# A change to a kernel

A Trainium2 kernel in raw Bass. Each change is traced through the code before it is run; then its result is given, and at the end why.

## The inputs

From the reference program:

~~~python
D_MODEL = 2048
BATCH = 1
SEQ = 256
DEPTH = 1
N_MIXERS = 2
GM_WIDTH = D_MODEL
GM_GROUPS = 8
GM_GROUP_DIM = GM_WIDTH // GM_GROUPS
GM_CHUNK = 128
NSA_HEAD_DIM = 128
NSA_HEADS = D_MODEL // NSA_HEAD_DIM
NSA_KV_HEADS = 4
NSA_GQA = NSA_HEADS // NSA_KV_HEADS
CMP_LEN = 32
CMP_STRIDE = 16
SEL_BLK = 64
SEL_TOPN = 16
SEL_LOCAL = 2
WINDOW = 512
Q_BLK = 128
FORCE = 1.0e4
NSA_Q_DIM = NSA_HEADS * NSA_HEAD_DIM
NSA_KV_DIM = NSA_KV_HEADS * NSA_HEAD_DIM
NSA_IN_DIM = NSA_Q_DIM + 6 * NSA_KV_DIM + 3 * NSA_HEADS
N_GROUPS = 4
EXP_PER_GROUP = 8
N_EXPERTS = N_GROUPS * EXP_PER_GROUP
TOP_K = 2
D_EXPERT = 512
MOE_BLK = 256
EPS = 1e-6
NEG = -1e30
kernel_name = "hybrid_gmlp_nsa_hmoe"
_drawn_inputs = setup_inputs
def setup_inputs(seed: int = 0) -> dict:
    key = jax.random.key(seed)
    keys = list(jax.random.split(key, 32))
    def nrm(shape, scale):
        return jax.random.normal(keys.pop(), shape, jnp.float32) * scale
    n_a = (DEPTH + N_MIXERS - 1) // N_MIXERS
    n_b = DEPTH // N_MIXERS
    Dh = NSA_HEAD_DIM
    return {
        "x": nrm((BATCH, SEQ, D_MODEL), 1.0),
        "norm_mix": 1.0 + nrm((DEPTH, D_MODEL), 0.02),
        "norm_ffn": 1.0 + nrm((DEPTH, D_MODEL), 0.02),
        "norm_final": 1.0 + nrm((D_MODEL,), 0.02),
        "a_w_in": nrm((n_a, D_MODEL, 2 * GM_WIDTH), D_MODEL ** -0.5),
        "a_ln_g": 1.0 + nrm((n_a, GM_WIDTH), 0.02),
        "a_ln_b": nrm((n_a, GM_WIDTH), 0.02),
        "a_w_s": nrm((n_a, GM_GROUPS, GM_CHUNK, GM_CHUNK), GM_CHUNK ** -0.5),
        "a_b_s": 1.0 + nrm((n_a, GM_GROUPS, GM_CHUNK), 0.02),
        "a_w_out": nrm((n_a, GM_WIDTH, D_MODEL), GM_WIDTH ** -0.5),
        "b_w_in": nrm((n_b, D_MODEL, NSA_IN_DIM), D_MODEL ** -0.5),
        "b_ck_pe": nrm((n_b, CMP_LEN, Dh), 0.1),
        "b_ck_w1": nrm((n_b, CMP_LEN * Dh, Dh), (CMP_LEN * Dh) ** -0.5),
        "b_ck_w2": nrm((n_b, Dh, Dh), Dh ** -0.5),
        "b_cv_pe": nrm((n_b, CMP_LEN, Dh), 0.1),
        "b_cv_w1": nrm((n_b, CMP_LEN * Dh, Dh), (CMP_LEN * Dh) ** -0.5),
        "b_cv_w2": nrm((n_b, Dh, Dh), Dh ** -0.5),
        "b_w_out": nrm((n_b, NSA_Q_DIM, D_MODEL), NSA_Q_DIM ** -0.5),
        "r_w_group": nrm((DEPTH, D_MODEL, N_GROUPS), D_MODEL ** -0.5),
        "r_b_group": nrm((DEPTH, N_GROUPS), 0.01),
        "r_w_exp": nrm((DEPTH, D_MODEL, N_EXPERTS), D_MODEL ** -0.5),
        "r_b_exp": nrm((DEPTH, N_EXPERTS), 0.01),
        "e_w_gate": nrm((DEPTH, N_EXPERTS, D_MODEL, D_EXPERT), D_MODEL ** -0.5),
        "e_w_up": nrm((DEPTH, N_EXPERTS, D_MODEL, D_EXPERT), D_MODEL ** -0.5),
        "e_w_down": nrm((DEPTH, N_EXPERTS, D_EXPERT, D_MODEL), D_EXPERT ** -0.5),
    }
def setup_inputs(seed=0):
    import zlib
    import numpy as np
    out = dict(_drawn_inputs(seed))
    spreads = {}
    factors = {'norm_final': 7.455,
     'a_ln_g': 20.812,
     'a_ln_b': 18.211,
     'a_b_s': 10.853,
     'r_b_group': 20.909,
     'r_b_exp': 16.46,
     'norm_ffn': 6.285}
    for name, (base, spread) in spreads.items():
        noise = np.random.default_rng([zlib.crc32(name.encode()), seed]).standard_normal(out[name].shape)
        drawn = base * np.exp(spread * noise) if base else spread * noise
        out[name] = jnp.asarray(drawn.astype(out[name].dtype))
    for name, factor in factors.items():
        out[name] = (out[name] * factor).astype(out[name].dtype)
    return out
~~~

## The kernel

This version passes the check below. Parts that the changes do not touch are left out, as marked.

~~~python
from contextlib import ExitStack
import concourse.bass as bass
from concourse import mybir
F32 = mybir.dt.float32
F32R = mybir.dt.float32r
I32 = mybir.dt.int32
BF16 = mybir.dt.bfloat16
ALU = mybir.AluOpType
ACT = mybir.ActivationFunctionType
AX_X = mybir.AxisListType.X
P = 128
EPS = 1e-6
CAP = 32
BIG = 1.0e30
def hybrid_layer(nc, x, norm_mix, norm_ffn, norm_final, w_in, ln_g, ln_b, w_s, b_s, w_out,
                 r_w_group, r_b_group, r_w_exp, r_b_exp, e_gate, e_up, e_down, out):
    _, T, D = x.shape
    NT = T // P
    KD = D // P
    NBLK = 512
    NB = D // NBLK
    GRP = w_s.shape[1]
    GD = D // GRP
    NGRP = r_w_group.shape[2]
    NEXP = r_w_exp.shape[2]
    EPG = NEXP // NGRP
    NR = NGRP + NEXP
    FE = e_gate.shape[3]
    FT = FE // P
    NC = 12
    KC = 4
    NDBL = 6
    HC = 8
    NQ = P // CAP
    MAXP = T // CAP
    assert (NT, KD, NB, FT, NQ, GD, NGRP * EPG) == (2, 16, 4, 4, 4, 256, NEXP)
    with ExitStack() as ctx:
        def sem(name):
            return ctx.enter_context(nc.semaphore(name))
        def sb(name, shape, dt=F32, stack=ctx):
            return stack.enter_context(nc.sbuf_tensor(name, shape, dt))
        ring = sb("ring", [P, NC, 2048])
        h = sb("h", [P, NT, D])
        v = sb("v", [P, NT, D])
        ident = sb("ident", [P, P])
        iota_cap = sb("iota_cap", [P, CAP])
        before = sb("before", [P, P], BF16)
        ones_bf = sb("ones_bf", [P, P], BF16)
        ones = sb("ones", [P, P])
        w_router = sb("w_router", [P, KD, NR])
        b_router = sb("b_router", [P, NR])
        col_rows = sb("col_rows", [2 * KD + GRP, P])
        cols_T = sb("cols_T", [P, 2 * KD + GRP])
        g_mix, g_ffn, bias_s = cols_T[:, 0:KD], cols_T[:, KD:2 * KD], cols_T[:, 2 * KD:2 * KD + GRP]
        v_stats = sb("v_stats", [P, NT, NB, 6])
        v_mean_var = sb("v_mean_var", [P, NT, 2])
        rows = sb("rows", [P, 12, NT])
        sumsq_h = sb("sumsq_h", [P, NT, NB])
        sumsq_o = sb("sumsq_o", [P, NT, NB])
        eps_col = sb("eps_col", [P, 1])
        iota_e = sb("iota_e", [P, NT, NEXP])
        mask = sb("mask", [P, NT, NEXP], BF16)
        rank_of = sb("rank_of", [P, NT, NEXP])
# ... lines 64 to 68 left out
        rstd_x, rms_x, ssq_x, rstd_v, std_v = (rows[:, i, :] for i in range(5))
        rstd_h, rms_h, ssq_h, rstd_o, rms_o, ssq_o = (rows[:, i, :] for i in range(5, 11))
        with ExitStack() as mixer:
            xT_hi = sb("xT_hi", [P, KD, T], F32R, mixer)
            xT_lo = sb("xT_lo", [P, KD, T], F32R, mixer)
            w_raw = sb("w_raw", [P, 4, 2, NBLK], F32, mixer)
            w_hi = sb("w_hi", [P, 2, 2, NBLK], F32R, mixer)
            w_lo = sb("w_lo", [P, 2, 2, NBLK], F32R, mixer)
            u = sb("u", [P, 2, NT, NBLK], F32, mixer)
            h_T = u[:, 0, :, :].rearrange("p a (b t) -> p (a b) t", t=T)
            square = u[:, 1, :, :]
        acc = sb("acc", [P, NT, D])
        late = sb("late", [P, 4, 2048])
        y = sb("y", [P, D])
        xeT = sb("xeT", [P, KC, NQ, CAP])
        gu = sb("gu", [P, 256])
        silu_g = sb("silu_g", [P, 2, 2 * CAP])
        hT = sb("hT", [P, 2, 2 * CAP])
        scatT = sb("scatT", [P, NT, P])
        scatT_x = sb("scatT_x", [CAP, NT, P])
        scat = sb("scat", [P, NT, P])
        scat_x = sb("scat_x", [P, NT, CAP])
        sel = sb("sel", [P, NT, CAP])
        iota_pass = sb("iota_pass", [P, CAP])
        with ExitStack() as router:
            lg = sb("lg", [P, NT, NR], F32, router)
            rt = sb("rt", [P, 12, NT, NEXP], F32, router)
            rc = sb("rc", [P, 8, NT], F32, router)
            rx = sb("rx", [P, 4, NEXP], F32, router)
        y_x = sb("y_x", [CAP, D])
        xe = w_router[:, :, :].rearrange("p k n -> p (k n)")[:, 0:NBLK]
        g_final = ring[:, 0, :]
        ws_raw = ring[:, 9, 0:GRP * P].rearrange("p (g s) -> p g s", g=GRP)
        ws_T = ring[:, 9, GRP * P:2 * GRP * P].rearrange("p (g s) -> p g s", g=GRP)
        g_ln, b_ln = ring[:, 10, :], ring[:, 11, :]
        bank = [ctx.enter_context(nc.psum_tensor(f"bank{i}", [P, NBLK], F32)) for i in range(8)]
        Z = [[bank[0], bank[1]], [bank[2], bank[3]]]
        X = bank[4:8]
        L = bank[6:8]
        R = bank[4]
        COUNTS = slice(128, 128 + NEXP)
        O = bank[0:4]
        XE, GU, TR, Y = bank[4], bank[5], bank[6], bank[7]
        x_in = [sem(f"x_in{q}") for q in range(NB)]
        raw_in = [sem(f"raw_in{s}") for s in range(4)]
        chunk_in = [sem(f"chunk_in{c}") for c in range(NC)]
        chunk_in_odd = [sem(f"chunk_in_odd{c}") for c in range(NDBL)]
        cols_in, cols_ps, cols_done = sem("cols_in"), sem("cols_ps"), sem("cols_done")
        ws_in, router_in, ln_in, final_in = sem("ws_in"), sem("router_in"), sem("ln_in"), sem("final_in")
        consts, ws_masked = sem("consts"), sem("ws_masked")
        xt_ps, xt_hi, xt_lo = sem("xt_ps"), sem("xt_hi"), sem("xt_lo")
        hi_done, lo_done, w_used = sem("hi_done"), sem("lo_done"), sem("w_used")
        v_ready, u_ready, y_done = sem("v_ready"), sem("u_ready"), sem("y_done")
        ln_step, ln_done, var_done, std_done = sem("ln_step"), sem("ln_done"), sem("var_done"), sem("std_done")
        wst_ps, wst_done = sem("wst_ps"), sem("wst_done")
        sv_ps, sv_done = sem("sv_ps"), sem("sv_done")
        yt_ps, yt_hi, yt_lo = sem("yt_ps"), sem("yt_hi"), sem("yt_lo")
        sumsq_x_done, rms_x_done, rstd_x_done = sem("sumsq_x_done"), sem("rms_x_done"), sem("rstd_x_done")
        h_done, sumsq_h_done = sem("h_done"), sem("sumsq_h_done")
        ht_ps, ht_act, ht_dve = sem("ht_ps"), sem("ht_act"), sem("ht_dve")
        router_w_ready, count_f_ready = sem("router_w_ready"), sem("count_f_ready")
        ssq_h_done, rms_h_done = sem("ssq_h_done"), sem("rms_h_done")
        logits_ps, mask_done, ranks_ps, exp_in, exp_done = (
            sem("logits_ps"), sem("mask_done"), sem("ranks_ps"), sem("exp_in"), sem("exp_done"))
        r_step, counts_ready, extra_ready, p_step = (
            sem("r_step"), sem("counts_ready"), sem("extra_ready"), sem("p_step"))
        acc_init, iota_moved = sem("acc_init"), sem("iota_moved")
        extras_over = sem("extras_over")
        chunk_used, no_more_passes = sem("chunk_used"), sem("no_more_passes")
        out_ready_act, acc_g_done = sem("out_ready_act"), sem("acc_g_done")
        ssq_o_done, ssq_o_sum, rms_o_done, rstd_o_done, out_ready, out_stored = (
            sem("ssq_o_done"), sem("ssq_o_sum"), sem("rms_o_done"), sem("rstd_o_done"), sem("out_ready"), sem("out_stored"))
        class PassSems:
            def __init__(self, s):
                self.sel = sem(f"sel_ready{s}")
                self.xe_ps = sem(f"xe_ps{s}")
                self.xe = sem(f"xe_ready{s}")
                self.xeT_ps = sem(f"xeT_ps{s}")
                self.xeT = sem(f"xeT_ready{s}")
                self.gu_ps = sem(f"gu_ps{s}")
                self.gu = sem(f"gu_ready{s}")
                self.tr_ps = sem(f"tr_ps{s}")
                self.silu = sem(f"silu_ready{s}")
                self.hT = sem(f"hT_ready{s}")
                self.y_ps = sem(f"y_ps{s}")
                self.y = sem(f"y_ready{s}")
                self.scat_ps = sem(f"scat_ps{s}")
                self.scatT = sem(f"scatT_ready{s}")
                self.scattered = sem(f"scattered{s}")
                self.o_free = sem(f"o_free{s}")
        first, extra = PassSems(""), PassSems("_x")
        def adds_done(n_scatters):
            return n_scatters * NT * NB + NB
        def w_in_half(col, hc):
            return w_in[0, hc * 2 * P:(hc + 1) * 2 * P, bass.ds(col, NBLK)].rearrange("(j p) n -> p j n", p=P)
        def w_out_half(col, hc):
            return w_out[0, hc * 2 * P:(hc + 1) * 2 * P, col:col + NBLK].rearrange("(j p) n -> p j n", p=P)
        def expert_chunk(e, c):
            if c < 8:
                w, k = (e_gate, e_up)[c % 2], c // 2
                return w[0, e, k * KC * P:(k + 1) * KC * P, :].rearrange("(j p) n -> p j n", p=P)
            return e_down[0, e, (c - 8) * P:(c - 7) * P, :]
        def slot_of(c, odd):
            if odd and c < NDBL:
                return v[:, c, :] if c < NT else late[:, c - NT, :]
            return ring[:, c, :]
        def load_chunk(sp, e, c, odd):
            dst = slot_of(c, odd)
            if c < 8:
                dst = dst.rearrange("p (j n) -> p j n", j=KC)
            sp.dma_start(dst, expert_chunk(e, c)).then_inc((chunk_in_odd if odd and c < NDBL else chunk_in)[c], 16)
        def wait_chunk(pe, c, g, q):
            if c >= NDBL:
                pe.wait_ge(chunk_in[c], 16 * (NQ * g + q + 1))
            else:
                pe.wait_ge((chunk_in, chunk_in_odd)[q % 2][c], 16 * (NQ // 2 * g + q // 2 + 1))
        def experts(eng, run_pass, scatter, after_extra, at_start=None, before_extra=None):
            with eng.Fori(0, NEXP // NQ) as g:
                for q in range(NQ):
                    e = NQ * g + q
                    count = eng.value_load(count_i[0:1, bass.ds(e, 1)], min_val=0, max_val=T)
                    if at_start is not None:
                        with eng.If(count <= CAP):
                            at_start()
                        with eng.Else():
                            eng.nop()
                    run_pass(first, e, q, e, g)
                    with eng.If(count > CAP):
                        eng.wait_ge(extra_ready, 1)
                        eng.wait_ge(first.y, e + 1)
                        eng.wait_ge(first.o_free, NT * NB * g + NB)
                        n_extra = eng.value_load(extra_i[0:1, bass.ds(e, 1)], min_val=1, max_val=MAXP - 1)
                        n_before = eng.value_load(extra_before_i[0:1, bass.ds(e, 1)], min_val=0,
                                                  max_val=T * 2 // CAP)
                        if before_extra is not None:
                            before_extra()
                        with eng.Fori(0, n_extra) as i:
                            run_pass(extra, n_before + i, q, e, g)
                            scatter(extra, n_before + i)
                        eng.wait_ge(extra.o_free, adds_done(n_before + n_extra))
                        after_extra()
                    with eng.Else():
                        eng.nop()
                scatter(first, g)
        block = ctx.enter_context(nc.Block())
        @block.sync
        def _(sp):
            def load_half(src, n, hc, fresh=False):
                if not fresh:
                    sp.wait_ge(lo_done, HC * n + hc - 3)
                sp.dma_start(w_raw[:, hc % 4, :, :], src).then_inc(raw_in[hc % 4], 16)
            for q in range(NB):
                cols = slice(q * NBLK, (q + 1) * NBLK)
                sp.dma_start(h[:, :, cols], x[0, :, cols].rearrange("(t p) d -> p t d", p=P)).then_inc(x_in[q], 16)
                load_half(w_in_half(D, q), 0, q, fresh=True)
            for n in range(2 * NB):
                col = D + n * NBLK if n < NB else (n - NB) * NBLK
                for hc in range(4 if n == 0 else 0, HC):
                    load_half(w_in_half(col, hc), n, hc)
                load_chunk(sp, 0, n, False)
            for n in range(NB):
                for hc in range(HC):
                    load_half(w_out_half(n * NBLK, hc), 2 * NB + n, hc)
                c = 2 * NB + n
                if c == 9:
                    sp.wait_ge(sv_ps, NT * GRP // 2)
                if c == 10:
                    sp.wait_ge(ln_done, NT * NB)
                load_chunk(sp, 0, c, False)
                if n in (1, 2):
                    if n == 1:
                        sp.wait_ge(yt_ps, KD // 2)
                    load_chunk(sp, 1, n - 1, True)
            def load_expert(e, odd):
                is_1 = isinstance(e, int)
                for c in range(NT if is_1 else 0, NC):
                    if c == 0:
                        sp.wait_ge(no_more_passes, e - 1)
                    if c == NDBL:
                        sp.wait_ge(no_more_passes, e)
                    if c < NDBL:
                        if not is_1:
                            sp.wait_ge(chunk_used, (NC - 3) * (e - 2) + c // 2 * 2 + 2)
                    elif c < 8:
                        sp.wait_ge(first.gu_ps, e)
                    elif c == NC - 1:
                        sp.wait_ge(first.y_ps, e)
                    else:
                        sp.wait_ge(chunk_used, (NC - 3) * (e - 1) + c - 1)
                    load_chunk(sp, e, c, odd)
            sp.wait_ge(w_used, 3 * NB * HC)
            load_expert(1, True)
            with sp.Fori(1, NEXP // 2) as m:
                load_expert(2 * m, False)
                load_expert(2 * m + 1, True)
            sp.dma_start(g_final, norm_final.rearrange("(a d) -> a d", a=1).partition_broadcast(P)
                         ).then_inc(final_in, 16)
            for t in range(NT):
                for j in range(2):
                    sp.wait_ge((out_ready, out_ready_act)[j], t + 1)
                    cols = slice(j * D // 2, (j + 1) * D // 2)
                    sp.dma_start(out[0, t * P:(t + 1) * P, cols], acc[:, t, cols]).then_inc(out_stored, 16)
            sp.wait_ge(out_stored, 16 * NT * 2)
        @block.gpsimd
        def _(pool):
            pool.memset(ones[:, :], 1.0).then_inc(p_step, 1)
            pool.memset(eps_col[:, :], EPS).then_inc(consts, 1)
            pool.wait_ge(p_step, 1)
            pool.affine_select(out=ident[:, :], in_=ones[:, :], compare_op=ALU.is_equal, fill=0.0, base=0,
                               pattern=[[-1, P]], channel_multiplier=1).then_inc(consts, 1)
            pool.dma_start(ws_raw, w_s[0].rearrange("g t s -> t g s")).then_inc(ws_in, 16)
            pool.dma_start(w_router[:, :, 0:NGRP], r_w_group[0].rearrange("(k p) n -> p k n", p=P)).then_inc(router_in, 16)
            pool.dma_start(w_router[:, :, NGRP:NR], r_w_exp[0].rearrange("(k p) n -> p k n", p=P)).then_inc(router_in, 16)
            pool.dma_start(b_router[:, 0:NGRP], r_b_group.partition_broadcast(P)).then_inc(router_in, 16)
            pool.dma_start(b_router[:, NGRP:NR], r_b_exp.partition_broadcast(P)).then_inc(router_in, 16)
            pool.dma_start(g_ln, ln_g.partition_broadcast(P)).then_inc(ln_in, 16)
            pool.dma_start(b_ln, ln_b.partition_broadcast(P)).then_inc(ln_in, 16)
            pool.affine_select(out=before[:, :], in_=ones[:, :], compare_op=ALU.is_gt, fill=0.0, base=0,
                               pattern=[[1, P]], channel_multiplier=-1).then_inc(consts, 1)
            pool.memset(ones_bf[:, :], 1.0).then_inc(consts, 1)
            pool.iota(iota_cap[:, :], pattern=[[1, CAP]], base=0, channel_multiplier=0,
                      allow_small_or_imprecise_dtypes=True).then_inc(consts, 1)
            pool.iota(iota_e[:, :, :], pattern=[[0, NT], [1, NEXP]], base=0, channel_multiplier=0,
                      allow_small_or_imprecise_dtypes=True).then_inc(consts, 1)
            pool.wait_ge(router_in, 16 * 4)
            pool.wait_ge(cols_done, 1)
# ... lines 295 to 301 left out
            for t in range(NT):
                pool.tensor_copy(acc[:, t, :], h[:, t, :]).then_inc(acc_init, 1)
            steps = [1]
            def then_step(ins):
                ins.then_inc(p_step, 1)
                steps[0] += 1
                pool.wait_ge(p_step, steps[0])
# ... lines 309 to 324 left out
        IDENT_READY, ALL_CONSTS = 2, 6
        @block.scalar
        def _(act):
# ... lines 328 to 332 left out
            act.wait_ge(cols_done, 1)
            def hi_half(n, hc, fresh=False):
                if not fresh:
                    act.wait_ge(w_used, HC * n + hc - 1)
                act.wait_ge(raw_in[hc % 4], 16 * (2 * n + hc // 4 + 1))
                act.copy(w_hi[:, hc % 2, :, :], w_raw[:, hc % 4, :, :]).then_inc(hi_done, 1)
            def gelu_block(n, parity, dst, done):
                act.wait_ge(w_used, HC * (n + 1))
                for t in range(NT):
                    act.activation(dst(t), Z[parity][t][:, :], ACT.Gelu_apprx_tanh,
                                   scale=rstd_x[:, t:t + 1]).then_inc(done, 1)
            def square_x(t):
                act.activation(v[:, t, :], h[:, t, :], ACT.Square, accum_out=ssq_x[:, t:t + 1]).then_inc(sumsq_x_done, 1)
            for hc in range(HC):
                for k in (2 * hc, 2 * hc + 1):
# ... lines 348 to 359 left out
            with act.Fori(0, NB // 2) as m:
                for i in range(2):
                    n = 2 * m + 1 + i
                    hi_half(n, 0)
                    hi_half(n, 1)
                    gelu_block(n - 1, i, lambda t: v[:, t, bass.ds((2 * m + i) * NBLK, NBLK)], v_ready)
                    for hc in range(2, HC):
                        hi_half(n, hc)
# ... lines 368 to 384 left out
            def bias_v(i):
                g, t = i // NT * 2, i % NT
                act.wait_ge(sv_ps, i + 1)
                for j in range(2):
                    r = act.activation(v[:, t, (g + j) * GD:(g + j + 1) * GD], X[i % 4][:, j * GD:(j + 1) * GD],
                                       ACT.Identity, bias=bias_s[:, g + j:g + j + 1])
                r.then_inc(sv_done, 1)
# ... lines 392 to 401 left out
            def yT_hi(i):
                act.wait_ge(w_used, HC * (2 * NB - 1) + i + 1)
                act.wait_ge(yt_ps, i + 1)
                act.copy(xT_hi[:, 2 * i:2 * i + 2, :], X[i % 4][:, :].rearrange("p (k t) -> p k t", k=2)
                         ).then_inc(yt_hi, 1)
# ... lines 407 to 420 left out
            def sumsq_block(b):
                for t in range(NT):
                    act.wait_ge(h_done, NT * b + t + 1)
                    act.activation(square[:, t, :], h[:, t, b * NBLK:(b + 1) * NBLK], ACT.Square,
                                   accum_out=sumsq_h[:, t, b:b + 1]).then_inc(sumsq_h_done, 1)
            def hT_first(b):
                act.wait_ge(ht_ps, 2 * b + 1)
                act.copy(h_T[:, 0:2, :], X[0][:, :].rearrange("p (k t) -> p k t", k=2)).then_inc(ht_act, 1)
# ... lines 429 to 440 left out
            act.activation(rows[:, 11, 0:1], eps_col[:, :], ACT.Exp)
            for i in range(2):
                act.wait_ge(exp_in, i + 1)
                src = (rt[:, 1, :, 0:NGRP], rc[:, 4, :])[i]
                act.activation((rt[:, 2, :, 0:NGRP], rc[:, 5, :])[i], src, ACT.Exp).then_inc(exp_done, 1)
            def run_pass(s, n, q, e, g):
                act.activation(rows[:, 11, 0:1], eps_col[:, :], ACT.Silu)
                act.wait_ge(s.xe_ps, n + 1)
                act.copy(xe, XE[:, :]).then_inc(s.xe, 1)
                act.wait_ge(s.gu_ps, n + 1)
                act.copy(gu[:, :], GU[:, 0:256]).then_inc(s.gu, 1)
                act.wait_ge(s.tr_ps, n + 1)
                act.activation(silu_g[:, :, :], TR[:, 0:256].rearrange("p (b c) -> p b c", b=2)[:, :, 0:2 * CAP],
                               ACT.Silu).then_inc(s.silu, 1)
                act.wait_ge(s.y_ps, n + 1)
                dst = y[q * CAP:(q + 1) * CAP, :] if s is first else y_x[:, :]
                for j in range(NB):
                    ins = act.copy(dst[:, j * NBLK:(j + 1) * NBLK], Y[j * CAP:(j + 1) * CAP, :])
                ins.then_inc(s.y, 1)
            def scatter(s, m):
                act.wait_ge(s.scat_ps, m + 1)
                if s is first:
                    act.copy(scatT[:, :, :], XE[:, 0:NT * P].rearrange("p (a t) -> p a t", a=NT)).then_inc(s.scatT, 1)
                else:
                    act.copy(scatT_x[:, :, :], XE[0:CAP, 0:NT * P].rearrange("p (a t) -> p a t", a=NT)
                             ).then_inc(s.scatT, 1)
            act.wait_ge(counts_ready, 1)
            experts(act, run_pass, scatter, after_extra=lambda: act.sem_inc(extras_over, 1))
            for t in range(NT):
                for j in range(NB):
                    act.wait_ge(first.o_free, adds_done(NEXP // NQ - 1) + NB * t + j + 1)
                    act.activation(ring[:, 1 + t, j * NBLK:(j + 1) * NBLK], acc[:, t, j * NBLK:(j + 1) * NBLK], ACT.Square,
                                   accum_out=sumsq_o[:, t, j:j + 1]).then_inc(ssq_o_done, 1)
                if t == 0:
                    act.activation(rows[:, 11, 0:1], eps_col[:, :], ACT.Sqrt)
            for t in range(NT):
                act.wait_ge(ssq_o_sum, t + 1)
                act.activation(rms_o[:, t:t + 1], ssq_o[:, t:t + 1], ACT.Sqrt, scale=1.0 / D,
                               bias=eps_col[:, :]).then_inc(rms_o_done, 1)
                act.wait_ge(rstd_o_done, t + 1)
                act.activation(acc[:, t, D // 2:D], h[:, t, D // 2:D], ACT.Copy, scale=rstd_o[:, t:t + 1]
                               ).then_inc(out_ready_act, 1)
        @block.vector
        def _(dve):
            dve.sem_inc(first.o_free, NB)
            dve.sem_inc(extra.o_free, NB)
            dve.wait_ge(cols_done, 1)
            def lo_half(n, hc):
                dve.wait_ge(hi_done, HC * n + hc + 1)
                dve.tensor_tensor(w_lo[:, hc % 2, :, :], w_raw[:, hc % 4, :, :],
                                  w_hi[:, hc % 2, :, :].bitcast(F32), ALU.subtract).then_inc(lo_done, 1)
            for hc in range(HC):
                for k in (2 * hc, 2 * hc + 1):
                    dve.wait_ge(xt_hi, k + 1)
                    dve.scalar_tensor_tensor(out=xT_lo[:, k, :], in0=X[k % 4][:, 0:T], scalar=g_mix[:, k:k + 1],
                                             in1=xT_hi[:, k, :].bitcast(F32), op0=ALU.mult, op1=ALU.subtract
                                             ).then_inc(xt_lo, 1)
                lo_half(0, hc)
            dve.wait_ge(rms_x_done, 1)
            dve.reciprocal(rstd_x, rms_x).then_inc(rstd_x_done, 1)
            with dve.Fori(1, NB + 1) as n:
                for hc in range(3):
                    lo_half(n, hc)
                for t in range(NT):
                    dve.wait_ge(v_ready, NT * n - NT + t + 1)
                    dve.bn_stats(v_stats[:, t, bass.ds(n - 1, 1), :], v[:, t, bass.ds((n - 1) * NBLK, NBLK)]
                                 ).then_inc(ln_step, 1)
                for hc in range(3, HC):
# ... lines 509 to 520 left out
            def norm_v(t, b):
                cols = slice(b * NBLK, (b + 1) * NBLK)
                dve.scalar_tensor_tensor(out=v[:, t, cols], in0=v[:, t, cols], scalar=v_mean_var[:, t, 0:1],
                                         in1=g_ln[:, cols], op0=ALU.subtract, op1=ALU.mult).then_inc(ln_step, 1)
                dve.wait_ge(ln_step, NT * NB + 2 + NB * t + b)
                dve.scalar_tensor_tensor(out=v[:, t, cols], in0=v[:, t, cols], scalar=rstd_v[:, t:t + 1],
                                         in1=b_ln[:, cols], op0=ALU.mult, op1=ALU.add).then_inc(ln_done, 1)
# ... lines 528 to 532 left out
            def gate_v(b):
                for t in range(NT):
                    dve.wait_ge(u_ready, NT * b + t + 1)
                    dve.wait_ge(sv_done, NT * (b + 1))
                    cols = slice(b * NBLK, (b + 1) * NBLK)
                    dve.tensor_tensor(v[:, t, cols], u[:, b % 2, t, :], v[:, t, cols], ALU.mult).then_inc(y_done, 1)
            n = NB + 2
# ... lines 540 to 543 left out
            def yT_lo(i):
                dve.wait_ge(yt_hi, i + 1)
                dve.tensor_tensor(xT_lo[:, 2 * i:2 * i + 2, :], X[i % 4][:, :].rearrange("p (k t) -> p k t", k=2),
                                  xT_hi[:, 2 * i:2 * i + 2, :].bitcast(F32), ALU.subtract).then_inc(yt_lo, 1)
# ... lines 548 to 561 left out
            def hT_second(b):
                dve.wait_ge(ht_ps, 2 * b + 2)
                dve.tensor_copy(h_T[:, 2:4, :], X[1][:, :].rearrange("p (k t) -> p k t", k=2)
                                ).then_inc(ht_dve, 1)
            def add_x(b):
                dve.wait_ge(w_used, HC * (2 * NB + b + 1))
                for t in range(NT):
                    cols = slice(b * NBLK, (b + 1) * NBLK)
                    dve.tensor_tensor(h[:, t, cols], Z[b % 2][t][:, :], h[:, t, cols], ALU.add).then_inc(h_done, 1)
            for b in range(NB - 1):
# ... lines 572 to 584 left out
            def then_step(ins):
                ins.then_inc(r_step, 1)
                steps[0] += 1
                dve.wait_ge(r_step, steps[0])
            def bc(ap, n):
                return ap.unsqueeze(2).to_broadcast([P, NT, n])
            def first_of(onehot, values, best, n, scratch):
                then_step(dve.tensor_tensor(scratch, values, bc(best, n), ALU.is_equal))
                then_step(dve.scalar_tensor_tensor(out=scratch, in0=scratch, scalar=-1000.0, in1=iota_e[:, :, 0:n],
                                                   op0=ALU.mult, op1=ALU.add))
                then_step(dve.tensor_reduce(rc[:, 7, :], scratch, AX_X, ALU.min))
                then_step(dve.tensor_tensor(onehot, scratch, bc(rc[:, 7, :], n), ALU.is_equal))
# ... lines 597 to 645 left out
            def run_pass(s, n, q, e, g):
# ... lines 647 to 652 left out
                for t in range(NT):
                    rank = rank_of[:, t, bass.ds(e, 1)]
                    dve.tensor_scalar(sel[:, t, :], iota[:, :], rank, rstd_h[:, t:t + 1], ALU.is_equal, ALU.mult)
                    dst = scat[:, t, q * CAP:(q + 1) * CAP] if s is first else scat_x[:, t, :]
                    ins = dve.tensor_scalar(dst, iota[:, :], rank, weight_of[:, t, bass.ds(e, 1)],
                                            ALU.is_equal, ALU.mult)
                ins.then_inc(s.sel, 1)
# ... lines 660 to 667 left out
            def scatter(s, m):
                for t in range(NT):
                    for j in range(NB):
                        dve.wait_ge(s.scattered, NT * NB * m + NB * t + j + 1)
                        cols = slice(j * NBLK, (j + 1) * NBLK)
                        dve.tensor_tensor(acc[:, t, cols], O[j][:, :], acc[:, t, cols], ALU.add).then_inc(s.o_free, 1)
            dve.wait_ge(acc_init, NT)
            def first_ranks():
                dve.tensor_copy(iota_pass[:, :], iota_cap[:, :])
                dve.drain()
            experts(dve, run_pass, scatter, after_extra=lambda: dve.sem_inc(extras_over, 1),
                    before_extra=first_ranks)
            dve.wait_ge(final_in, 16)
            dve.wait_ge(first.xe_ps, NEXP)
            for t in range(NT):
                for j in range(NB):
                    cols = slice(j * NBLK, (j + 1) * NBLK)
                    dve.wait_ge(first.o_free, adds_done(NEXP // NQ - 1) + NB * t + j + 1)
                    dve.tensor_tensor(h[:, t, cols], acc[:, t, cols], g_final[:, cols], ALU.mult).then_inc(acc_g_done, 1)
            for t in range(NT):
                dve.wait_ge(ssq_o_done, NB * (t + 1))
# ... lines 689 to 692 left out
                dve.wait_ge(rstd_o_done, t + 1)
                dve.tensor_scalar(acc[:, t, 0:D // 2], h[:, t, 0:D // 2], rstd_o[:, t:t + 1], None, ALU.mult
                                  ).then_inc(out_ready, 1)
        @block.tensor
        def _(pe):
# ... lines 698 to 701 left out
            def transpose_x(k):
                pe.wait_ge(x_in[k * P // NBLK], 16)
                if k >= 4:
                    pe.wait_ge(xt_lo, k - 3)
                for t in range(NT):
                    ins = pe.transpose(X[k % 4][:, t * P:(t + 1) * P], h[:, t, k * P:(k + 1) * P], ident[:, :])
                ins.then_inc(xt_ps, 1)
            def column_block(n, parity, ready=None, midway=None):
                for hc in range(HC):
                    pe.wait_ge(lo_done, HC * n + hc + 1)
                    for j in range(2):
                        k = 2 * hc + j
                        if ready is not None:
                            ready(k)
                        for t in range(NT):
                            toks = slice(t * P, (t + 1) * P)
                            for part, (a, b) in enumerate(((xT_hi, w_hi), (xT_hi, w_lo), (xT_lo, w_hi))):
                                ins = pe.matmul(Z[parity][t][:, :], a[:, k, toks], b[:, hc % 2, j, :],
                                                start=(k == 0 and part == 0), stop=(k == KD - 1 and part == 2))
                    ins.then_inc(w_used, 1)
                    if midway is not None:
                        midway(hc)
            for k in range(4):
                transpose_x(k)
            pe.wait_ge(cols_done, 1)
            def next_x(hc):
                for k in (2 * hc + 4, 2 * hc + 5):
                    if k < KD:
                        transpose_x(k)
# ... lines 731 to 742 left out
            def mix_v(i):
                g, t = i // NT * 2, i % NT
                if i == 0:
                    pe.wait_ge(wst_done, GRP // 2)
                    pe.wait_ge(ln_done, NT * NB)
                if i >= 4:
                    pe.wait_ge(sv_done, i - 3)
                for j in range(2):
                    ins = pe.matmul(X[i % 4][:, j * GD:(j + 1) * GD], ws_T[:, g + j, :],
                                    v[:, t, (g + j) * GD:(g + j + 1) * GD], start=True, stop=True)
                ins.then_inc(sv_ps, 1)
            pe.wait_ge(u_ready, NT)
            column_block(NB + 2, 0, midway=mix_v)
            def transpose_y(i):
                pe.wait_ge(y_done, NT * (i // 2 + 1))
                if i < 4:
                    pe.wait_ge(sv_done, NT * GRP // 2)
                else:
                    pe.wait_ge(yt_lo, i - 3)
                for j in range(2):
                    for t in range(NT):
                        ins = pe.transpose(X[i % 4][:, j * T + t * P:j * T + (t + 1) * P],
                                           v[:, t, (2 * i + j) * P:(2 * i + j + 1) * P], ident[:, :])
                ins.then_inc(yt_ps, 1)
            pe.wait_ge(u_ready, 2 * NT)
            column_block(NB + 3, 1, midway=lambda hc: transpose_y(hc) if hc < HC - 2 else None)
            def transpose_h(b):
                pe.wait_ge(h_done, NT * (b + 1))
# ... lines 771 to 781 left out
            def logits(b):
                if b == 0:
                    pe.wait_ge(router_w_ready, 1)
                pe.wait_ge(ht_act, b + 1)
                pe.wait_ge(ht_dve, b + 1)
                for t in range(NT):
                    for k in range(4 * b, 4 * b + 4):
                        ins = pe.matmul(L[t][:, 0:NR], h_T[:, k - 4 * b, t * P:(t + 1) * P], w_router[:, k, :],
                                        start=(k == 0), stop=(k == KD - 1))
                    if b == NB - 1:
                        ins.then_inc(logits_ps, 1)
            for b in range(NB):
                def midway(hc):
                    if b == 0 and hc in (1, 2):
                        transpose_y(HC - 2 + hc - 1)
                    if b and hc == 3:
                        transpose_h(b - 1)
                    if b and hc == 6:
                        logits(b - 1)
                if b < 2:
                    pe.wait_ge(u_ready, NT * (b + 3))
                else:
                    pe.wait_ge(h_done, NT * (b - 1))
                column_block(2 * NB + b, b % 2, (lambda k: pe.wait_ge(yt_lo, k // 2 + 1)) if b == 0 else None, midway)
            transpose_h(NB - 1)
            logits(NB - 1)
            pe.wait_ge(consts, ALL_CONSTS)
            pe.wait_ge(mask_done, 1)
            pe.matmul(R[:, 0:NEXP], before[:, :], mask[:, 0, :], start=True, stop=True)
            pe.matmul(R[:, NEXP:2 * NEXP], ones_bf[:, :], mask[:, 0, :], start=True, stop=False)
            pe.matmul(R[:, NEXP:2 * NEXP], before[:, :], mask[:, 1, :], start=False, stop=True)
            pe.matmul(R[:, COUNTS], ones_bf[:, :], mask[:, 0, :], start=True, stop=False)
            pe.matmul(R[:, COUNTS], ones_bf[:, :], mask[:, 1, :], start=False, stop=True).then_inc(ranks_ps, 1)
            def run_pass(s, n, q, e, g):
                is_first = s is first
                pe.wait_ge(s.sel, n + 1)
                for t in range(NT):
                    for j in range(NB):
                        ins = pe.matmul(XE[j * CAP:(j + 1) * CAP, :], sel[:, t, :],
                                        h[:, t, j * NBLK:(j + 1) * NBLK], start=(t == 0), stop=(t == NT - 1))
                ins.then_inc(s.xe_ps, 1)
                pe.wait_ge(s.xe, n + 1)
                for b in range(KC):
                    ins = pe.transpose(TR[:, b * P:(b + 1) * P], xe[:, b * P:(b + 1) * P], ident[:, :])
                ins.then_inc(s.xeT_ps, 1)
                pe.wait_ge(s.xeT, n + 1)
                for kc in range(FT):
                    if is_first:
                        wait_chunk(pe, 2 * kc, g, q)
                        wait_chunk(pe, 2 * kc + 1, g, q)
                    for kk in range(KC):
                        for c in range(NQ):
                            half = kk * FE + (c % 2) * 256
                            ins = pe.matmul(GU[c * CAP:(c + 1) * CAP, 0:256], xeT[:, kk, kc, :],
                                            slot_of(2 * kc + c // 2, q % 2)[:, half:half + 256],
                                            start=(kc == 0 and kk == 0), stop=(kc == FT - 1 and kk == KC - 1))
                    if is_first and kc < FT - 1:
                        ins.then_inc(chunk_used, 2)
                ins.then_inc(s.gu_ps, 1)
                if is_first and q == NQ - 1:
                    transpose_scat(first)
                pe.wait_ge(s.gu, n + 1)
                for b in range(2):
                    ins = pe.transpose(TR[:, b * P:(b + 1) * P], gu[:, b * P:(b + 1) * P], ident[:, :])
                ins.then_inc(s.tr_ps, 1)
                pe.wait_ge(s.hT, n + 1)
                for f in range(FT):
                    if is_first:
                        wait_chunk(pe, 8 + f, g, q)
                    for j in range(NB):
                        ins = pe.matmul(Y[j * CAP:(j + 1) * CAP, :], hT[:, f % 2, (f // 2) * CAP:(f // 2 + 1) * CAP],
                                        ring[:, 8 + f, j * NBLK:(j + 1) * NBLK], start=(f == 0), stop=(f == FT - 1))
                    if is_first and f < FT - 1:
                        ins.then_inc(chunk_used, 1)
                ins.then_inc(s.y_ps, 1)
                if not is_first:
                    transpose_scat(extra)
            def transpose_scat(s):
                for t in range(NT):
                    if s is first:
                        ins = pe.transpose(XE[:, t * P:(t + 1) * P], scat[:, t, :], ident[:, :])
                    else:
                        ins = pe.transpose(XE[0:CAP, t * P:(t + 1) * P], scat_x[:, t, :], ident[:, :])
                ins.then_inc(s.scat_ps, 1)
            def scatter(s, m):
                a, b = (scatT, y) if s is first else (scatT_x, y_x)
                pe.wait_ge(s.scatT, m + 1)
                pe.wait_ge(s.y, NQ * (m + 1) if s is first else m + 1)
                for t in range(NT):
                    for j in range(NB):
                        pe.wait_ge(s.o_free, NT * NB * m + NB * t + j + 1)
                        pe.matmul(O[j][:, :], a[:, t, :], b[:, j * NBLK:(j + 1) * NBLK],
                                  start=True, stop=True).then_inc(s.scattered, 1)
            pe.wait_ge(counts_ready, 1)
            experts(pe, run_pass, scatter, at_start=lambda: pe.sem_inc(no_more_passes, 1),
                    after_extra=lambda: pe.sem_inc(no_more_passes, 1))
_INS = ["x", "norm_mix", "norm_ffn", "norm_final", "a_w_in", "a_ln_g", "a_ln_b", "a_w_s", "a_b_s", "a_w_out",
        "r_w_group", "r_b_group", "r_w_exp", "r_b_exp", "e_w_gate", "e_w_up", "e_w_down"]
def kernel(**inputs):
    import numpy as _np
    import concourse.bacc as _bacc
    from concourse.bass_utils import run_bass_kernel_spmd as _run
    nc = _bacc.Bacc("TRN2", target_bir_lowering=False, num_devices=1)
    arrays, args = {}, []
    for name in _INS:
        a = _np.ascontiguousarray(inputs[name])
        arrays[f"in_{name}"] = a
        args.append(nc.dram_tensor(f"in_{name}", a.shape, mybir.dt.from_np(a.dtype), kind="ExternalInput").ap())
    out = nc.dram_tensor("out_h", inputs["x"].shape, F32, kind="ExternalOutput").ap()
    hybrid_layer(nc, *args, out)
    r = _run(nc, [arrays], core_ids=[0])
    return r.results[0]["out_h"]
~~~

## The check

Each version is built for the chip and then run in the instruction-level simulator with its race detector on. The run must end, and the outputs must be finite and agree with the reference within bounds. A version can fail by a data race, a semaphore race, a deadlock, NaN or inf, wrong values, a read of memory that it has not written, or a refusal by the build. The simulator fills memory that was never written with NaN and refuses most reads of bytes that still belong to an earlier tile.

## Change 1, to the kernel above

~~~diff
--- before.py
+++ after.py
@@ -29,7 +29,7 @@
     FT = FE // P
     NC = 12
     KC = 4
-    NDBL = 6
+    NSGL = 6
     HC = 8
     NQ = P // CAP
     MAXP = T // CAP
@@ -97,7 +97,7 @@
             rx = sb("rx", [P, 4, NEXP], F32, router)
         y_x = sb("y_x", [CAP, D])
         xe = w_router[:, :, :].rearrange("p k n -> p (k n)")[:, 0:NBLK]
-        g_final = ring[:, 0, :]
+        g_final = ring[:, NSGL, :]
         ws_raw = ring[:, 9, 0:GRP * P].rearrange("p (g s) -> p g s", g=GRP)
         ws_T = ring[:, 9, GRP * P:2 * GRP * P].rearrange("p (g s) -> p g s", g=GRP)
         g_ln, b_ln = ring[:, 10, :], ring[:, 11, :]
@@ -112,7 +112,7 @@
         x_in = [sem(f"x_in{q}") for q in range(NB)]
         raw_in = [sem(f"raw_in{s}") for s in range(4)]
         chunk_in = [sem(f"chunk_in{c}") for c in range(NC)]
-        chunk_in_odd = [sem(f"chunk_in_odd{c}") for c in range(NDBL)]
+        chunk_in_odd = {c: sem(f"chunk_in_odd{c}") for c in range(NSGL, NC)}
         cols_in, cols_ps, cols_done = sem("cols_in"), sem("cols_ps"), sem("cols_done")
         ws_in, router_in, ln_in, final_in = sem("ws_in"), sem("router_in"), sem("ln_in"), sem("final_in")
         consts, ws_masked = sem("consts"), sem("ws_masked")
@@ -169,16 +169,16 @@
                 return w[0, e, k * KC * P:(k + 1) * KC * P, :].rearrange("(j p) n -> p j n", p=P)
             return e_down[0, e, (c - 8) * P:(c - 7) * P, :]
         def slot_of(c, odd):
-            if odd and c < NDBL:
-                return v[:, c, :] if c < NT else late[:, c - NT, :]
+            if odd and c >= NSGL:
+                return v[:, c - NSGL, :] if c < NSGL + NT else late[:, c - NSGL - NT, :]
             return ring[:, c, :]
         def load_chunk(sp, e, c, odd):
             dst = slot_of(c, odd)
             if c < 8:
                 dst = dst.rearrange("p (j n) -> p j n", j=KC)
-            sp.dma_start(dst, expert_chunk(e, c)).then_inc((chunk_in_odd if odd and c < NDBL else chunk_in)[c], 16)
+            sp.dma_start(dst, expert_chunk(e, c)).then_inc((chunk_in_odd if odd and c >= NSGL else chunk_in)[c], 16)
         def wait_chunk(pe, c, g, q):
-            if c >= NDBL:
+            if c < NSGL:
                 pe.wait_ge(chunk_in[c], 16 * (NQ * g + q + 1))
             else:
                 pe.wait_ge((chunk_in, chunk_in_odd)[q % 2][c], 16 * (NQ // 2 * g + q // 2 + 1))
@@ -238,29 +238,21 @@
                 if n in (1, 2):
                     if n == 1:
                         sp.wait_ge(yt_ps, KD // 2)
-                    load_chunk(sp, 1, n - 1, True)
-            def load_expert(e, odd):
-                is_1 = isinstance(e, int)
-                for c in range(NT if is_1 else 0, NC):
+                    load_chunk(sp, 1, NSGL + n - 1, True)
+            def load_expert(e, odd, chunks):
+                for c in chunks:
                     if c == 0:
-                        sp.wait_ge(no_more_passes, e - 1)
-                    if c == NDBL:
                         sp.wait_ge(no_more_passes, e)
-                    if c < NDBL:
-                        if not is_1:
-                            sp.wait_ge(chunk_used, (NC - 3) * (e - 2) + c // 2 * 2 + 2)
-                    elif c < 8:
-                        sp.wait_ge(first.gu_ps, e)
-                    elif c == NC - 1:
-                        sp.wait_ge(first.y_ps, e)
-                    else:
-                        sp.wait_ge(chunk_used, (NC - 3) * (e - 1) + c - 1)
+                    if c < NSGL:
+                        sp.wait_ge(chunk_used, (NSGL // 2) * (e - 1) + c // 2 + 1)
                     load_chunk(sp, e, c, odd)
             sp.wait_ge(w_used, 3 * NB * HC)
-            load_expert(1, True)
+            load_expert(1, True, range(NSGL + NT, NC))
+            load_expert(1, True, range(NSGL))
             with sp.Fori(1, NEXP // 2) as m:
-                load_expert(2 * m, False)
-                load_expert(2 * m + 1, True)
+                load_expert(2 * m, False, range(NC))
+                load_expert(2 * m + 1, True, range(NC))
+            sp.wait_ge(first.gu_ps, NEXP - 1)
             sp.dma_start(g_final, norm_final.rearrange("(a d) -> a d", a=1).partition_broadcast(P)
                          ).then_inc(final_in, 16)
             for t in range(NT):
@@ -469,7 +461,7 @@
             for t in range(NT):
                 for j in range(NB):
                     act.wait_ge(first.o_free, adds_done(NEXP // NQ - 1) + NB * t + j + 1)
-                    act.activation(ring[:, 1 + t, j * NBLK:(j + 1) * NBLK], acc[:, t, j * NBLK:(j + 1) * NBLK], ACT.Square,
+                    act.activation(ring[:, NSGL + 1 + t, j * NBLK:(j + 1) * NBLK], acc[:, t, j * NBLK:(j + 1) * NBLK], ACT.Square,
                                    accum_out=sumsq_o[:, t, j:j + 1]).then_inc(ssq_o_done, 1)
                 if t == 0:
                     act.activation(rows[:, 11, 0:1], eps_col[:, :], ACT.Sqrt)
@@ -835,8 +827,8 @@
                             ins = pe.matmul(GU[c * CAP:(c + 1) * CAP, 0:256], xeT[:, kk, kc, :],
                                             slot_of(2 * kc + c // 2, q % 2)[:, half:half + 256],
                                             start=(kc == 0 and kk == 0), stop=(kc == FT - 1 and kk == KC - 1))
-                    if is_first and kc < FT - 1:
-                        ins.then_inc(chunk_used, 2)
+                    if is_first and kc < NSGL // 2:
+                        ins.then_inc(chunk_used, 1)
                 ins.then_inc(s.gu_ps, 1)
                 if is_first and q == NQ - 1:
                     transpose_scat(first)
@@ -850,9 +842,7 @@
                         wait_chunk(pe, 8 + f, g, q)
                     for j in range(NB):
                         ins = pe.matmul(Y[j * CAP:(j + 1) * CAP, :], hT[:, f % 2, (f // 2) * CAP:(f // 2 + 1) * CAP],
-                                        ring[:, 8 + f, j * NBLK:(j + 1) * NBLK], start=(f == 0), stop=(f == FT - 1))
-                    if is_first and f < FT - 1:
-                        ins.then_inc(chunk_used, 1)
+                                        slot_of(8 + f, q % 2)[:, j * NBLK:(j + 1) * NBLK], start=(f == 0), stop=(f == FT - 1))
                 ins.then_inc(s.y_ps, 1)
                 if not is_first:
                     transpose_scat(extra)
~~~

### Trace

1. Hunks in order.
   - `NDBL = 6` becomes `NSGL = 6`: chunks 0..5 are single-buffered, 6..11 double-buffered.
   - `g_final` moves from `ring[:, 0, :]` to `ring[:, 6, :]`.
   - `chunk_in_odd` becomes a dict with keys 6..11.
   - `slot_of`, `load_chunk` and `wait_chunk` swap their ranges; `v` and `late` hold odd chunks 6..11.
   - The prologue loads expert 1 chunks 6 and 7 instead of 0 and 1.
   - `load_expert` takes `chunks` and drops the `first.gu_ps`, `first.y_ps` and old `chunk_used` waits.
   - Expert 1 is issued as 8..11, then 0..5. A wait `first.gu_ps >= 31` precedes the `g_final` load.
   - The ACT square scratch moves from `ring[1 + t]` to `ring[7 + t]`.
   - PE increments `chunk_used` by 1 at kc = 0, 1, 2; the increments by 2 and those in the down loop go. The down matmul reads `slot_of(8 + f, q % 2)`.

2. Slot map. Odd c=6 gives `v[:, 0, :]`, c=7 gives `v[:, 1, :]` (7 < 8), c=8 gives `late[:, 0, :]`, c=11 gives `late[:, 3, :]`. `late` has 4 rows, so the last index is legal. Chunks 6 and 7 are gate/up and pass `if c < 8` for the rearrange; 8..11 are flat [128, 2048] down chunks. PE at kc=3 uses `2 * kc + c // 2` = 6 or 7, and down uses 8..11. Writer and reader therefore agree on slot and layout. A matmul moving operand in `late` is SBUF F32, as it was in `ring`, and is 512 wide.

3. Semaphore lookup. For odd c=6, `load_chunk` picks the dict entry 6, and `(chunk_in, chunk_in_odd)[1][6]` finds the same one. For odd c=3 both sides use `chunk_in[3]`; the dict is never indexed below 6.

4. Counts. Single chunk c: expert e = 4g+q waits 16*(e+1), and each expert adds 16. Expert 0 waits 16, expert 17 waits 288, expert 31 waits 512. Double chunk: expert 17 (g=4, q=1) waits 16*(8+0+1)=144; odd experts 1,3,...,17 are nine loads, 144. Expert 31 waits 16*(14+1+1)=256, sixteen odd loads. These match.

5. Could two loads in flight share a semaphore, the hazard on which the Trainium skill's DMA page warns? A single chunk for e+1 is issued only after PE consumed that chunk of e, whose full count PE had awaited. A double chunk for e+2 is issued after `chunk_used` shows expert e+1's kc=2 matmuls done, later on PE than its waits for expert e. One load per semaphore is in flight.

6. Prologue writes to `v`. At n=1, `sp.wait_ge(yt_ps, KD // 2)` waits for 8, all eight `transpose_y` calls, before `load_chunk(sp, 1, 6, True)`; n=2 follows on the same queue with c=7. The last listed readers of `v` are those transposes. The destination bytes are those of the former chunks 0 and 1.

7. `late` lies over former mixer buffers: `acc` takes 16 KiB where `xT_hi` was, and `late` takes 32 KiB where `xT_lo` and `w_raw` were. Expert 1 chunks 8..11 come after `w_used >= 96`, when all twelve column blocks have finished. Each of those blocks awaited `lo_done`, which follows the last read of `w_raw`. `h_T`, in `u` 64 KiB into the region, is not reached.

8. Single slots. PE adds 3 per expert: kc=0 frees 0,1; kc=1 frees 2,3; kc=2 frees 4,5. The load waits `3 * (e - 1) + c // 2 + 1`. For e=1: 1,1,2,2,3,3. For e=16: 46,46,47,47,48,48. For e=31: 91..93, and 93 = 31 experts, 0..30. Expert 31's own increments end at 96, unneeded. Each first-pass read of the slot is covered, since matmuls complete in program order by the Trainium skill's TensorE page and the increment sits on the last matmul of its kc.

9. Extra passes also read slots 0..5 and carry no increment. Could the next expert overwrite them early? `sp.wait_ge(no_more_passes, e)` at c=0 needs experts 0..e-1 to have contributed. An expert above CAP contributes only through `after_extra`, placed after `eng.wait_ge(extra.o_free, adds_done(n_before + n_extra))`. Those adds follow the scatter matmuls, issued after the chunk reads. An expert at or below CAP contributes at its start, but has no extra pass, and `chunk_used` guards its first pass. The sequencer-level increment thus carries no unfinished read.

10. Double slots have no own wait now. Chunk 6 of e follows chunk 5's wait, `chunk_used >= 3e`. For e=2 that is 6: expert 1's kc=2 has completed, so expert 0's kc=3, down matmuls and extra passes, earlier on PE, have completed. For e=3, 9 means expert 2's kc=2, past every expert 1 read of `v` and `late`. For e=31, 93 is past expert 29. The removed `gu_ps` and `y_ps` waits are covered.

11. Deadlock? Expert 1: chunks 8..11 go out at once; chunk 0 waits for expert 0's kc=0 and its extras, all fed by expert 0's prologue loads. For a middle e=16, SP waits on expert 15, whose twelve chunks were issued earlier on SP. If expert 15 has extras, they need its chunks 6..11, already issued. PE at expert 16 then waits for chunks SP is free to issue. No cycle forms.

12. End. `g_final` enters `ring[6]`, last used by expert 30. `gu_ps >= 31` covers its first pass; its extras are covered by expert 31's `no_more_passes >= 31`. Expert 31 reads `v` and `late` for its double chunks and ring 0..5 for the rest.

13. ACT writes ring 7 and 8 after `first.o_free` reaches 60+1: the final scatter's add, beyond all PE reads of expert 30 and beyond the loads PE awaited. They are disjoint from `ring[6]`, read by DVE after `final_in`.

14. Builder side: each matmul carries one increment; kc=3 takes only `gu_ps`. The expressions in m are linear. Space is unchanged. Omitted lines in `kernel` and `run_pass` do not decide any of these points.

15. Weighing: no fault was found. The riskiest new access is the overwrite of slots 6..11 without a wait of their own, closed by the preceding c=5 wait `chunk_used >= 3e` and PE's order. The forecast is a pass.

Verdict before the run: it passes the check (chance of passing: 90 in 100).

### Result

The version passed the check.

## Why change 1 passed

A near version failed with a data race:

~~~text
RaceCondition: Single-core race (core 0)
READ(ring) without proper synchronization with prior op WRITE(ring) that updates chunk_in8 to 32, but this READ only waited on chunk_in8 >= 16. The prior op is SDMA packets on HWDGE queue of SP (qSPDynamicHW) engines 0,1,2,3,4,5,6,7,8,9,10,11,12,13,14,15 (#132 on engine 0).
Prior Instruction I-327 :  SP DMACopy out=[dt.float32@ring_set+16384:[[24576, 128], [1, 2048]], R64[SP_bcreg0_lo:SP_bcreg0_hi]] in=[dt.float32@in_e_w_down_set:R[SP_tmp_296][[2048, 128], [1, 2048]], R64[SP_bcreg0_lo:SP_bcreg0_hi]] queue=qSPDynamicHW mode=Copy oob_is_err=True cce_op=AluOpType.bypass single_packet=False ant_dge_precooked=True  update:S[chunk_in8]+=16
[cut]
~~~

From that version to this one:

~~~diff
--- before.py
+++ after.py
@@ -253,4 +253,5 @@
                 load_expert(2 * m, False, range(NC))
                 load_expert(2 * m + 1, True, range(NC))
+            sp.wait_ge(first.gu_ps, NEXP - 1)
             sp.dma_start(g_final, norm_final.rearrange("(a d) -> a d", a=1).partition_broadcast(P)
                          ).then_inc(final_in, 16)
@@ -842,5 +843,5 @@
                     for j in range(NB):
                         ins = pe.matmul(Y[j * CAP:(j + 1) * CAP, :], hT[:, f % 2, (f // 2) * CAP:(f // 2 + 1) * CAP],
-                                        ring[:, 8 + f, j * NBLK:(j + 1) * NBLK], start=(f == 0), stop=(f == FT - 1))
+                                        slot_of(8 + f, q % 2)[:, j * NBLK:(j + 1) * NBLK], start=(f == 0), stop=(f == FT - 1))
                 ins.then_inc(s.y_ps, 1)
                 if not is_first:
~~~

The easiest place to break is the down projection. After the change, odd experts load chunks 8..11 into `late[:, 0, :]` to `late[:, 3, :]`, and `wait_chunk` follows them through `chunk_in_odd`. The matmul must take the same buffer, and `slot_of(8 + f, q % 2)` makes it do so.

The near version read `ring[:, 8 + f, ...]` for every expert. Its message names a write to `ring` at offset 16384, which is 8 × 2048, so slot 8, from `in_e_w_down_set`, raising `chunk_in8` to 32. The second load counted there is expert 2's. The reader had only `chunk_in8 >= 16`. It is likely expert 1's down matmul, whose own wait is on `chunk_in_odd[8]`; the reading instruction is cut from the message. SP issues expert 2's chunk 8 after `chunk_used >= 6`, reached at expert 1's kc=2, before its down matmuls, so nothing orders the two.

In the kernel before the change, down chunks of both parities lived in `ring`, guarded by `chunk_used` and `first.y_ps`, so the same operand was right there. With `slot_of`, expert 2's load and expert 1's reads use different buffers. The same `chunk_used >= 6` then suffices for reuse, since expert 0's down reads are earlier on PE and the Trainium skill's TensorE page has matmuls complete in program order. The deciding rule, same slot for load, wait and read, comes from the code.

The trace in hindsight. The forecast was right. Step 2 decided it by matching the down operand to `late`, and step 10 by showing that `chunk_used >= 3e` releases slots of the expert two back. Recounted: 6, 9 and 93 for experts 2, 3 and 31; 144 and 256 for the odd waits; 60+1 for the final adds. Step 14 rested partly on left-out lines, "Omitted lines in `kernel` and `run_pass` do not decide any of these points"; the pass settles that doubt for the simulator only. A run on the chip: not run.

To carry over. When double buffering moves to other chunks, check for each moved chunk that load destination, semaphore and matmul operand choose the same buffer by parity, and that the wait releasing the slot comes after the last read of that buffer.
